# A change to a kernel

A Trainium2 kernel in Tile for eight cores. Each change is traced through the code before it is run; then its result is given, and at the end why.

## The inputs

From the reference program:

~~~python
D_MODEL = 1024
BATCH = 1
SEQ = 1024
DEPTH = 1
HEAD_DIM = 64
ATTN_HEADS = 8
ATTN_KV_HEADS = 2
ATTN_GROUP = ATTN_HEADS // ATTN_KV_HEADS
WINDOW = 128
ATTN_WIDTH = ATTN_HEADS * HEAD_DIM
ATTN_KV_WIDTH = ATTN_KV_HEADS * HEAD_DIM
RET_HEADS = 4
RET_HEAD_DIM = 128
RET_WIDTH = RET_HEADS * RET_HEAD_DIM
RET_CHUNK = 128
PEER_HEADS = 8
PEER_N_KEYS = 128
PEER_N_EXPERTS = PEER_N_KEYS * PEER_N_KEYS
PEER_QUERY_DIM = 256
PEER_HALF_DIM = PEER_QUERY_DIM // 2
PEER_TOPK = 16
PEER_BLOCK = 128
DEEPNORM_ALPHA = (2 * DEPTH) ** 0.25
DEEPNORM_BETA = (8 * DEPTH) ** -0.25
LN_EPS = 1e-5
GN_EPS = 1e-5
IN_SPLITS = (ATTN_WIDTH, ATTN_KV_WIDTH, ATTN_KV_WIDTH, RET_WIDTH, RET_WIDTH, RET_WIDTH, RET_WIDTH, D_MODEL, D_MODEL)
IN_WIDTH = sum(IN_SPLITS)
V_COLUMN_GROUPS = (2, 5)
kernel_name = "hybrid_swa_retention_peer_deepnorm"
_drawn_inputs = setup_float32
def setup_float32(seed: int = 0) -> dict:
    key = jax.random.key(0)
    ks = jax.random.split(key, 16)
    f32 = jnp.float32
    def normal(k, shape, scale):
        return jax.random.normal(k, shape, f32) * scale
    col_scale = np.concatenate([np.full((w,), DEEPNORM_BETA if i in V_COLUMN_GROUPS else 1.0, np.float32)
                                for i, w in enumerate(IN_SPLITS)])
    return {
        "x": normal(ks[0], (BATCH, SEQ, D_MODEL), 1.0),
        "w_in": normal(ks[1], (DEPTH, D_MODEL, IN_WIDTH), D_MODEL ** -0.5) * jnp.asarray(col_scale),
        "attn_sinks": normal(ks[2], (DEPTH, ATTN_HEADS), 0.5),
        "ret_gn_gain": 1.0 + normal(ks[3], (DEPTH, RET_WIDTH), 0.02),
        "w_attn_branch": normal(ks[4], (DEPTH, ATTN_WIDTH, D_MODEL), DEEPNORM_BETA * ATTN_WIDTH ** -0.5),
        "w_ret_branch": normal(ks[5], (DEPTH, RET_WIDTH, D_MODEL), DEEPNORM_BETA * RET_WIDTH ** -0.5),
        "w_out": normal(ks[6], (DEPTH, D_MODEL, D_MODEL), DEEPNORM_BETA * D_MODEL ** -0.5),
        "ln_mix_gain": 1.0 + normal(ks[7], (DEPTH, D_MODEL), 0.02),
        "ln_mix_bias": normal(ks[8], (DEPTH, D_MODEL), 0.02),
        "w_peer_query": normal(ks[9], (DEPTH, D_MODEL, PEER_HEADS * PEER_QUERY_DIM), D_MODEL ** -0.5),
        "peer_sub_keys": normal(ks[10], (DEPTH, 2, PEER_N_KEYS, PEER_HALF_DIM), PEER_HALF_DIM ** -0.5),
        "peer_down": normal(ks[11], (DEPTH, PEER_N_EXPERTS, D_MODEL), D_MODEL ** -0.5),
        "peer_up": normal(ks[12], (DEPTH, PEER_N_EXPERTS, D_MODEL), DEEPNORM_BETA),
        "ln_ffn_gain": 1.0 + normal(ks[13], (DEPTH, D_MODEL), 0.02),
        "ln_ffn_bias": normal(ks[14], (DEPTH, D_MODEL), 0.02),
    }
def setup_float32(seed=0):
    import zlib
    import numpy as np
    out = dict(_drawn_inputs(seed))
    spreads = {}
    factors = {'attn_sinks': 4.683, 'ret_gn_gain': 5.16, 'ln_ffn_gain': 2.741, 'ln_ffn_bias': 2.873}
    for name, (base, spread) in spreads.items():
        noise = np.random.default_rng([zlib.crc32(name.encode()), seed]).standard_normal(out[name].shape)
        drawn = base * np.exp(spread * noise) if base else spread * noise
        out[name] = __import__('jax').numpy.asarray(drawn.astype(out[name].dtype))
    for name, factor in factors.items():
        out[name] = (out[name] * factor).astype(out[name].dtype)
    return out
def setup_inputs():
    return {k: jnp.asarray(v).astype(jnp.bfloat16) for k, v in setup_float32(0).items()}
~~~

## The kernel

This version passes the check below. Parts that the changes do not touch are left out, as marked.

~~~python
import contextlib
import ml_dtypes
import numpy as np
import concourse.bass as bass
import concourse.tile as tile
from concourse import mybir
AF = mybir.ActivationFunctionType
ALU = mybir.AluOpType
AX = mybir.AxisListType
BF = mybir.dt.bfloat16
FH = mybir.dt.float16
F32 = mybir.dt.float32
U32 = mybir.dt.uint32
GRP = [list(range(8))]
ALPHA = 2.0 ** 0.25
EPS = 1e-5
def input_shard_spec():
    return {}
def _tables():
    h = np.arange(4, dtype=np.float64)
    lg = np.log1p(-(2.0 ** (-5.0 - h)))
    pos = np.arange(128, dtype=np.float64)
# ... lines 23 to 44 left out
    sel[p, 8 + p % 16] = 1.0
    return tab, w, nd.astype(ml_dtypes.bfloat16), blk, sel
def kernel(tc, ins, outs):
    nc = tc.nc
# ... lines 49 to 57 left out
    io_np = np.broadcast_to(np.arange(128)[:, None], (128, 16)).astype(np.float16).reshape(1, 2048)
    t_io = nc.inline_tensor(io_np.copy(), name="t_io")
    pairs = [a << 4 | b for a in range(4) for b in range(16)] + [a << 4 | b for a in range(4, 16) for b in range(4)]
    t_pos = nc.inline_tensor(np.array(list(range(128)) + pairs, dtype=np.uint32).reshape(1, 240), name="t_pos")
    NH = 3
    NS = 2
    NC = 8 - NH
    ND = 8 - NS
    x_d = ins["x"]
    win = ins["w_in"][0].rearrange("(k p) n -> p k n", p=128)
    pid = nc.sync.partition_id()
    V, S, G, T, D = nc.vector, nc.scalar, nc.gpsimd, nc.tensor, nc.sync
    with tc.sbuf_pool(name="c", bufs=1) as gp, \
         tc.tile_pool(name="dr", bufs=1, space=bass.MemoryType.DRAM) as dp, \
         tc.psum_pool(name="pq", bufs=1) as pq, \
         tc.manual_schedule(), contextlib.ExitStack() as es:
        es1 = contextlib.ExitStack()
        cp = es1.enter_context(tc.sbuf_pool(name="p1", bufs=1))
        def ps(dt=F32, shape=(128, 512)):
            return pq.tile(list(shape), dt, name="ps", tag="ps", bufs=7)
        ident = gp.tile([128, 128], BF, name="ident")
        xall = cp.tile([128, 8, 1024], BF, name="xall", tag="w16")
        pidS = S.partition_id()
        D.dma_start(out=xall[:, 0, :], in_=x_d[0, 0:128, :])
        D.dma_start(out=ident[:], in_=t_id[:, :])
        D.dma_start(out=xall[:, 1, :], in_=x_d[0, 128:256, :])
        winA = cp.tile([128, 8, 352], BF, name="winA", tag="winA")
        for eng, i, h in ((S, pidS, 0), (D, pid, 4)):
            eng.dma_start(out=winA[:, h:h + 4, :], in_=win[:, h:h + 4, bass.ds(i * 352, 352)])
        for b in range(2, 8):
            D.dma_start(out=xall[:, b, :], in_=x_d[0, b * 128:(b + 1) * 128, :])
        winB = cp.tile([128, 8, 256], BF, name="winB", tag="wB")
        D.dma_start(out=winB[:], in_=win[:, :, bass.ds(pid * 256 + 2816, 256)])
        identh = gp.tile([128, 128], FH, name="identh")
        D.dma_start(out=identh[:], in_=t_idh[:, :])
        tab3 = cp.tile([128, 3, 512], FH, name="tab3")
        D.dma_start(out=tab3[:], in_=t_tab[:, :, :, :].rearrange("p a h t -> p a (h t)"))
        nd = cp.tile([128, 256], BF, name="nd")
        D.dma_start(out=nd[:], in_=t_nd[bass.ds(pid, 1), :, :].rearrange("a p f -> (a p) f"))
        wts = cp.tile([128, 7, 4], FH, name="wts")
        D.dma_start(out=wts[:].rearrange("p m h -> p (m h)"), in_=t_w[bass.ds(pid, 1), :, :].rearrange("a p f -> (a p) f"))
        sink = cp.tile([128, 8], BF, name="sink")
        D.dma_start(out=sink[:], in_=ins["attn_sinks"][0:1, :].to_broadcast([128, 8]))
        gng = cp.tile([128, 512], BF, name="gng")
        D.dma_start(out=gng[:], in_=ins["ret_gn_gain"][0:1, :].to_broadcast([128, 512]))
        xc = cp.tile([128, 1024], BF, name="xc")
        D.dma_start(out=xc[:], in_=x_d[0, bass.ds(pid * 128, 128), :])
        lgr = cp.tile([16, 128], BF, name="lgr")
        D.dma_start(out=lgr[0:8, :], in_=ins["ln_mix_gain"][0].rearrange("(k p) -> k p", p=128))
        D.dma_start(out=lgr[8:16, :], in_=ins["ln_mix_bias"][0].rearrange("(k p) -> k p", p=128))
        sub = cp.tile([128, 2, 128], BF, name="sub")
        D.dma_start(out=sub[:], in_=ins["peer_sub_keys"][0].rearrange("a n d -> n a d"))
        wab = cp.tile([128, 4, 1024], BF, name="wab")
        D.dma_start(out=wab[:], in_=ins["w_attn_branch"][0].rearrange("(k p) n -> p k n", p=128))
        wrb = cp.tile([128, 4, 1024], BF, name="wrb")
# ... lines 113 to 115 left out
        mhalf = gp.tile([128, 8], F32, name="mhalf")
        V.memset(mhalf[:], -0.5)
        hsA = cp.tile([128, 9, 352], FH, name="hsA", tag="hsA")
        V.memset(hsA[:, 0, :], 0.0)
        hsB = cp.tile([128, 8, 256], FH, name="hsB")
        hA = cp.tile([128, 8, 352], FH, name="hA")
        hP = cp.tile([128, 8, 352], FH, name="hP")
        hB = cp.tile([128, 8, 256], FH, name="hB")
        ckv = cp.tile([128, 512], BF, name="ckv")
        ckva = cp.tile([128, 8, 512], BF, name="ckva", tag="ckva")
        x1T = gp.tile([128, 8, 128], FH, name="x1T")
        x1A = gp.tile([128, 8, 8, 128], FH, name="x1A", tag="x16")
        with tc.collective(replica_groups=GRP, shared_outs=[hA[:], hP[:], hB[:], ckva[:], x1A[:]], sems=5) as cc:
            xT = gp.tile([128, 8, 1024], BF, name="xT", tag="xT16")
            def tx(b):
                pt = ps(BF, (128, 8, 128))
                for k in range(8):
                    T.transpose(pt[:, k, :], xall[:, b, k * 128:(k + 1) * 128], ident[:])
                V.tensor_copy(xT[:, :, b * 128:(b + 1) * 128], pt[:])
            def mm_pe(b):
                p = ps()
                for k in range(8):
                    T.matmul(p[:, :256], xT[:, k, b * 128:(b + 1) * 128], winB[:, k, :], start=(k == 0), stop=(k == 7))
                return p
            def mm_b(b, eng):
                eng(hsB[:, b, :], mm_pe(b)[:, :256])
            tx(0)
            tx(1)
            for b in range(8):
# ... lines 145 to 147 left out
                for k in range(8):
                    T.matmul(p[:, :352], xT[:, k, b * 128:(b + 1) * 128], winA[:, k, :], start=(k == 0), stop=(k == 7))
                S.copy(hsA[:, b + 1, :], p[:, :352])
            for o, b0, sem in ((hA, 1, 0), (hP, 0, 4)):
                cc.remote_dma_broadcast_einops(o[:], hsA[:, b0:b0 + 8, :], remote_sem=cc.sems[sem], rearrange="R p S x -> S p R x")
# ... lines 153 to 157 left out
            idS = cp.tile([128, 8, 128], BF, name="idS")
            for h in range(8):
                V.tensor_scalar(idS[:, h, :], ident[:], 2.0 ** (-(h + 1)), None, op0=ALU.mult)
            nsk = cp.tile([128, 8], F32, name="nsk")
            V.tensor_scalar(nsk[:], sink[:], -1.0, None, op0=ALU.mult)
            mm_b(0, V.tensor_copy)
            kaT = cp.tile([128, 256], FH, name="kaT")
# ... lines 165 to 168 left out
            lgc = cp.tile([128, 16], F32, name="lgc")
            skT = gp.tile([128, 2, 128], BF, name="skT")
            S.copy(lgc[:], pt[:, 0, 0:16])
            S.copy(skT[:], pt[:, 1:3, :])
            mm_b(1, S.copy)
            mm_b(2, S.copy)
            qv = cp.tile([128, 4, 2, 64], FH, name="qv")
            V.tensor_copy(qv[:], fa[:, 0:512].rearrange("p (g m d) -> p m g d", g=2, m=4))
            kdec = cp.tile([128, 512], FH, name="kdec")
# ... lines 178 to 180 left out
            for m in range(4):
                T.transpose(pt[:, m, :], qv[:, m].rearrange("p g d -> p (g d)"), identh[:])
            T.transpose(pt[:, 4, :], fa[:, 512:640], identh[:])
            qaT = cp.tile([128, 4, 128], FH, name="qaT")
            S.mul(qaT[:], pt[:, 0:4, :], 0.125)
            pc = ps()
            for h in range(4):
                T.matmul(pc[:, h * 128:(h + 1) * 128], kdec[:, h * 128:(h + 1) * 128], vr[:, h * 128:(h + 1) * 128], start=True, stop=True)
            V.tensor_copy(ckv[:].rearrange("p (e h) -> p h e", h=4), pc[:].rearrange("p (h e) -> p h e", h=4))
            V.tensor_copy(kaT[:, 128:256], pt[:, 4, :])
# ... lines 191 to 196 left out
            wo = cp.tile([128, 8, 1024], BF, name="wo", tag="w16")
# ... lines 198 to 201 left out
            wqt = [gp.tile([128, 1, 2048], BF, name="wq%d" % q, tag="w4%d" % q) for q in range(4)]
            wqt += [gp.tile([128, 2, 2048], BF, name="wq%d" % q, tag="w8%d" % q) for q in range(2)]
            wq = [t[:, q, :] for t in wqt for q in range(t.shape[1])]
            def load_wq(ks):
                for k in ks:
                    D.dma_start(out=wq[k], in_=ins["w_peer_query"][0, k * 128:(k + 1) * 128, :])
# ... lines 208 to 213 left out
            qrT = cp.tile([128, 4, 128], FH, name="qrT")
            V.tensor_scalar(qrT[:], ptr[:, 0:4, :], 128.0 ** -0.5, None, op0=ALU.mult)
            krT = cp.tile([128, 4, 128], FH, name="krT")
            S.copy(krT[:], ptr[:, 4:8, :])
            fg = cp.tile([128, 512], F32, name="fg")
            G.tensor_tensor(fg[:], fa[:, 2304:2816], gng[:], op=ALU.mult)
            qrD = cp.tile([128, 4, 128], FH, name="qrD")
            G.tensor_tensor(qrD[:].rearrange("p h t -> p (h t)"), qrT[:].rearrange("p h t -> p (h t)"), tab3[:, 2, :], op=ALU.mult)
            mx = cp.tile([128, 8], F32, name="mx")
            nmx = cp.tile([128, 8], F32, name="nmx")
            pr = cp.tile([128, 8, 256], FH, name="pr", tag="pr")
            sums = cp.tile([128, 8], F32, name="sums")
# ... lines 226 to 247 left out
            esk = cp.tile([128, 8], F32, name="esk")
            V.tensor_tensor(esk[:], nmx[:], nsk[:], op=ALU.subtract)
            S.activation(esk[:], esk[:], AF.Exp)
            tg = cp.tile([128, 512], FH, name="tg")
# ... lines 252 to 258 left out
            rP = cp.tile([128, 4, 128], FH, name="rP")
# ... lines 260 to 262 left out
            rsum = cp.tile([128, 8], F32, name="rsum")
            V.reciprocal(rsum[:], sums[:])
            prT = cp.tile([128, 16, 128], FH, name="prT", tag="winA")
            gsil = cp.tile([128, 512], F32, name="gsil")
            pro = [ps(), ps()]
            def tr_pr(q4):
                p = ps(FH, (128, 8, 128))
                for j in range(8):
                    hd, s = (q4 * 8 + j) // 2, j % 2
                    T.transpose(p[:, j, :], pr[:, hd, s * 128:(s + 1) * 128], identh[:])
                S.copy(prT[:, q4 * 8:(q4 + 1) * 8, :], p[:])
# ... lines 274 to 281 left out
            st = cp.tile([128, 4, 6], F32, name="st")
            mv = cp.tile([128, 4, 2], F32, name="mv")
            rstd = cp.tile([128, 4], F32, name="rstd")
            rn = cp.tile([128, 512], F32, name="rn")
            ret = cp.tile([128, 512], FH, name="ret")
# ... lines 287 to 305 left out
            aT = cp.tile([128, 8, 128], FH, name="aT")
# ... lines 307 to 323 left out
            dst0 = cp.tile([128, 4, 1024], BF, name="dst0", tag="ckva")
# ... lines 325 to 327 left out
            lng = cp.tile([128, 1024], BF, name="lng")
            D.dma_start(out=lng[:], in_=ins["ln_mix_gain"][0:1, :].to_broadcast([128, 1024]))
            lnb = cp.tile([128, 1024], BF, name="lnb")
            D.dma_start(out=lnb[:], in_=ins["ln_mix_bias"][0:1, :].to_broadcast([128, 1024]))
            pos = gp.tile([128, 240], U32, name="pos")
            D.dma_start(out=pos[:], in_=t_pos[0:1, :].to_broadcast([128, 240]))
            attn = cp.tile([128, 8, 64], FH, name="attn")
# ... lines 335 to 337 left out
            th = cp.tile([128, 2, 1024], FH, name="th", tag="pr")
            tab = cp.tile([128, 2, 1024], FH, name="tab", tag="hsA")
            dwa = gp.tile([128, 8, 8, 128], BF, name="dwa", tag="xT16")
            dwT = [dwa[:, q] for q in range(8)]
            def trans_pe(src, tag="ps"):
                p = pq.tile([128, 8, 128], BF, name=tag, tag=tag, bufs=1 if tag == "sp" else 7)
                for k in range(8):
                    T.transpose(p[:, k, :], src[:, k * 128:(k + 1) * 128], ident[:])
                return p
            def trans(i, src, tag="ps"):
                S.copy(dwT[i], trans_pe(src, tag)[:])
            pa, pb = [ps(), ps()], [ps(), ps()]
            def branch(p, w, c0, hf):
                for c in range(4):
                    T.matmul(p[hf][:], aT[:, c0 + c, :], w[:, c, hf * 512:(hf + 1) * 512], start=(c == 0), stop=(c == 3))
# ... lines 353 to 365 left out
            mg = cp.tile([128, 1024], FH, name="mg")
            mgT = cp.tile([128, 8, 128], FH, name="mgT")
# ... lines 368 to 387 left out
            z1 = cp.tile([128, 1024], F32, name="z1", tag="wB")
            s6 = cp.tile([128, 4, 6], F32, name="s6")
# ... lines 390 to 393 left out
            m2 = cp.tile([128, 2], F32, name="m2")
            V.bn_aggr(m2[:], s6[:])
            r1 = cp.tile([128, 1], F32, name="r1")
            V.tensor_scalar(r1[:], m2[:, 1:2], EPS, None, op0=ALU.add)
            G.tensor_tensor(r1[:], r1[:], mhalf[:, 0:1], op=ALU.pow)
            nb = cp.tile([128, 1], F32, name="nb")
            V.scalar_tensor_tensor(nb[:], m2[:, 0:1], -1.0, r1[:], op0=ALU.mult, op1=ALU.mult)
            x1n = cp.tile([128, 1024], FH, name="x1n")
# ... lines 402 to 414 left out
        x1h = gp.tile([128, 1024], FH, name="x1h")
        G.tensor_tensor(x1h[:], x1n[:], lng[:], op=ALU.mult)
        G.tensor_tensor(x1h[:], x1h[:], lnb[:], op=ALU.add)
        blk = gp.tile([128, 128], F32, name="blk")
        gb2 = gp.tile([128, 2, 128], BF, name="gb2")
        sel = gp.tile([128, 24], FH, name="sel")
        x1p = gp.tile([128, 8, 128], FH, name="x1p")
        pk3 = gp.tile([128, 3, 8, 16], FH, name="pk3")
        pT = gp.tile([128, 3, 128], FH, name="pT")
        x1d = dp.tile([128, 1024], FH, name="x1d")
        qT = cp.tile([128, 16, 128], FH, name="qT", tag="wkv")
        hs_ = gp.tile([128, 16, 128], F32, name="hs_", tag="hs")
        def query(h):
            p = ps()
            for j in range(2):
                for k in range(8):
                    T.matmul(p[:, j * 128:(j + 1) * 128], wq[k][:, (h * 2 + j) * 128:(h * 2 + j + 1) * 128], x1T[:, k, :],
                             start=(k == 0), stop=(k == 7))
            S.copy(qT[:, h * 2:h * 2 + 2, :], p[:, 0:256].rearrange("p (a t) -> p a t", a=2))
        def score(h):
            p = ps()
            for j in range(2):
                T.matmul(p[:, j * 128:(j + 1) * 128], qT[:, h * 2 + j, :], skT[:, j, :], start=True, stop=True)
            V.scalar_tensor_tensor(hs_[:, h * 2:h * 2 + 2, :].bitcast(U32), p[:, 0:256].rearrange("p (a t) -> p a t", a=2).bitcast(U32),
                                   0xFFFFFF80, pos[:, 0:128].unsqueeze(1).to_broadcast([128, 2, 128]),
                                   op0=ALU.bitwise_and, op1=ALU.bitwise_or)
        hv = gp.tile([128, 16, 16], F32, name="hv")
        def top16(rows, vals):
            for r, v in zip(rows, vals):
                V.max(v[:, 0:8], r)
            for r, v in zip(rows, vals):
                V.match_replace(r, v[:, 0:8], r, -3e38)
            for r, v in zip(rows, vals):
                V.max(v[:, 8:16], r)
        def top_half(h):
            top16([hs_[:, h * 2 + u, :] for u in range(2)], [hv[:, h * 2 + u, :] for u in range(2)])
# ... lines 451 to 468 left out
        dwT += [t[:, q] for t in [gp.tile([128, 2, 8, 128], BF, name="dwT%d" % q, tag="w4%d" % q) for q in range(4)] for q in range(2)]
        es1.close()
        p2 = es.enter_context(tc.sbuf_pool(name="p2", bufs=1, reuse_waits="tile"))
        io = p2.tile([128, 128, 16], FH, name="io")
        act = p2.tile([128, 16, NC, 128], FH, name="act")
        uw = p2.tile([128, 16, 1024], BF, name="uw")
        grv = [p2.tile([128, 8, 256], FH, name="grv%d" % c) for c in range(ND)]
        yrv = [p2.tile([128, 8, 128], BF, name="yrv%d" % c, tag="yrv", bufs=ND - 1) for c in range(ND - 1)]
        yh = [p2.tile([128, 8, 64], BF, name="yh%d" % a) for a in range(2)]
        orb = p2.tile([128, 8, 256], BF, name="orb")
        orw = [orb[(c - ND) * 64:(c - ND + 1) * 64] for c in range(ND, 8)]
        orv = [t[0:64].bitcast(BF) for t in grv] + orw
        es3 = contextlib.ExitStack()
        p3 = es3.enter_context(tc.sbuf_pool(name="p3", bufs=1, reuse_waits="tile"))
        dst = []
        def load_down(q):
            t = p3.tile([128, 2, 1024], BF, name="dst%d" % q, tag="dst", bufs=3)
            D.dma_start(out=t[:], in_=dsrc[:, bass.ds(pid * 16 + 4 + q * 2, 2), :])
            dst.append(t)
        for q in range(3):
            load_down(q)
        def down(i, mid=None):
            for hf in range(2):
                if hf and mid:
                    mid()
                p = ps()
                for k in range(8):
                    T.matmul(p[:, 0:64 * NC], dwT[i][:, k, :], x1A[:, hf * 4:(hf + 1) * 4, k, 0:16 * NC],
                             start=(k == 0), stop=(k == 7))
                S.activation(act[:, i].rearrange("p c (r t) -> p r c t", r=8)[:, hf * 4:hf * 4 + 4],
                             p[:, 0:64 * NC].rearrange("p (r c t) -> p r c t", r=4, c=NC), AF.Gelu)
        hi = p3.tile([128, 16, 16], U32, name="hi")
        cand = p3.tile([128, 8, 112], F32, name="cand")
# ... lines 502 to 518 left out
        eiA = p2.tile([128, NH, 16], U32, name="eiA")
        gcA = p2.tile([128, NH, 16], F32, name="gcA")
        eiF = p3.tile([128, NH, 16], F32, name="eiF")
        pick = p3.tile([128, 2, NH, 8, 16], FH, name="pick")
        pv = identh[:, NC * 16:128].rearrange("p (c t) -> p c t", t=16).unsqueeze(2).to_broadcast([128, NH, 8, 16])
        G.tensor_copy(pick[:, 0], pv)
        G.tensor_scalar(pick[:, 1], pick[:, 0], 128.0, None, op0=ALU.mult)
        hk = lambda a: pk3[:, a].rearrange("p h k -> p (h k)")
        def own_head(o, p, cs):
            n = cs.stop - cs.start
            t = p3.tile([128, NH, 8, 16], F32, name="own", tag="own")
            V.tensor_tensor(t[:, cs], p[:, cs.start * 128:cs.stop * 128].rearrange("p (c h k) -> p c h k", c=n, h=8),
                            sel[:, 0:8].unsqueeze(1).unsqueeze(3).to_broadcast([128, n, 8, 16]), op=ALU.mult)
            r = o if o is gcA else eiF
            V.tensor_reduce(r[:, cs], t[:, cs].rearrange("p c h k -> p c k h"), axis=AX.X, op=ALU.add)
            if r is eiF:
                V.tensor_copy(o[:, cs], r[:, cs])
        def pick_index():
            p = ps()
            for c in range(NH):
                for a in range(2):
                    T.matmul(p[:, c * 128:(c + 1) * 128], pick[:, 1 - a, c].rearrange("p h t -> p (h t)"), hk(a),
                             start=(a == 0), stop=(a == 1))
            own_head(eiA, p, slice(0, 1))
            own_head(eiA, p, slice(1, NH))
        def pick_gate():
            p = ps()
            for c in range(NH):
                T.matmul(p[:, c * 128:(c + 1) * 128], pick[:, 0, c].rearrange("p h t -> p (h t)"), hk(2), start=True, stop=True)
            own_head(gcA, p, slice(0, NH))
        def step(i, mid=None):
            if i < 6:
                trans(4 + 2 * i, dst[i][:, 0, :])
                trans(5 + 2 * i, dst[i][:, 1, :])
                if i + 3 < 6:
                    load_down(i + 3)
            down(i, mid)
        tv = p3.tile([128, 8, 16], F32, name="tv")
        for h in range(0, 8, 2):
            top16([cand[:, h + u, :] for u in range(2)], [tv[:, h + u, :] for u in range(2)])
        gt = p3.tile([128, 8, 16], F32, name="gt")
        step(0)
        hie = gp.tile([128, 16, 16, 16], FH, name="hie", tag="hs")
        for a in range(2):
            G.tensor_copy(hie[:, a * 8:a * 8 + 8], hi[:].rearrange("p (h a) s -> p a h s", a=2)[:, a].unsqueeze(3).to_broadcast([128, 8, 16, 16]))
        step(1)
        step(2)
        usrc = ins["peer_up"][0].rearrange("(i j) d -> j i d", j=128)[:, bass.ds(pid * 16, 16), :]
        def load_up(b4):
            D.dma_start(out=uw[:, b4 * 4:(b4 + 1) * 4, :], in_=usrc[:, b4 * 4:(b4 + 1) * 4, :])
        for b4 in range(4):
            load_up(b4)
        ab = p3.tile([128, 2, 128], U32, name="ab")
# ... lines 572 to 574 left out
        abh = p3.tile([128, 2, 8, 16], FH, name="abh")
        V.tensor_copy(abh[:].rearrange("p a h k -> p a (h k)"), ab[:])
        oh = gp.tile([128, 16, 16, 16], FH, name="oh", tag="w80")
        abk = abh[:].rearrange("p a h k -> p (a h) k")
        for rs in (slice(0, 4), slice(4, 16)):
            V.tensor_tensor(oh[:, rs], abk[:, rs].unsqueeze(2).to_broadcast([128, rs.stop - rs.start, 16, 16]),
                            io[:, 0:16, :].unsqueeze(1).to_broadcast([128, rs.stop - rs.start, 16, 16]), op=ALU.is_equal)
        V.tensor_tensor(gt[:], tv[:], tv[:, :, 0:1].to_broadcast([128, 8, 16]), op=ALU.subtract)
        step(3)
        S.activation(gt[:], gt[:], AF.Tanh, scale=0.5)
        G.tensor_tensor(oh[:, 0:4], oh[:, 0:4], hie[:, 0:4], op=ALU.mult)
        V.tensor_tensor(oh[:, 4:16], oh[:, 4:16], hie[:, 4:16], op=ALU.mult)
        for w in (8, 4, 2):
            V.tensor_tensor(oh[:, :, 0:w, :], oh[:, :, 0:w, :], oh[:, :, w:2 * w, :], op=ALU.add)
        V.tensor_tensor(pk3[:, 0:2].rearrange("p a h k -> p (a h) k"), oh[:, :, 0, :], oh[:, :, 1, :], op=ALU.add)
        step(4)
        step(5, pick_index)
        gbuf = {}
        ring = []
        def gather(c, k, up_row):
            t = ring.pop(0)
            G.indirect_dma_start(out=t, out_offset=None, in_=ins["peer_up" if up_row else "peer_down"][0],
                                 in_offset=bass.IndirectOffsetOnAxis(ap=eiA[:, c - NC, k:k + 1], axis=0))
            if up_row:
                rows.append((c, k, t, slot[0]))
            else:
                gbuf[c, k] = t
        rows = []
        def more(tag, n=4):
            t = gp.tile([128, n, 1024], BF, name="gring_" + tag, tag=tag)
            ring.extend(t[:, q, :] for q in range(n))
        todo = [(c, k) for c in range(NC, 8) for k in range(16)]
        gq = [(c, k, False) for c, k in todo] + [(c, k, True) for c in range(ND, 8) for k in range(16)]
        slot = [-1]
        def feed(n):
            for _ in range(n):
                if gq and ring:
                    gather(*gq.pop(0))
        more("hs")
        feed(4)
        gq_ = p3.tile([128, 8, 16], F32, name="gq_")
        V.tensor_scalar(gq_[:], gt[:], -1.0, 1.0, op0=ALU.mult, op1=ALU.add)
        V.reciprocal(gq_[:], gq_[:])
        V.scalar_tensor_tensor(gt[:], gt[:], 1.0, gq_[:], op0=ALU.add, op1=ALU.mult)
        gs = p3.tile([128, 8], F32, name="gs")
        V.tensor_reduce(gs[:], gt[:], axis=AX.X, op=ALU.add)
        V.reciprocal(gs[:], gs[:])
        V.tensor_tensor(gt[:], gt[:], gs[:].unsqueeze(2).to_broadcast([128, 8, 16]), op=ALU.mult)
        V.tensor_copy(pk3[:, 2], gt[:])
        step(6)
        step(7)
        pick_gate()
        pt = ps(FH, (128, 8, 128))
        for a in range(3):
            T.transpose(pt[:, a, :], pk3[:, a].rearrange("p h k -> p (h k)"), identh[:])
        V.tensor_copy(pT[:], pt[:, 0:3, :])
        es3.close()
        p4 = es.enter_context(tc.sbuf_pool(name="p4", bufs=1, reuse_waits="tile"))
        with tc.collective(replica_groups=GRP, shared_outs=[t[:] for t in grv + yrv + yh + [orb]], sems=25) as cc:
            xr, gc, acc = {}, {}, {}
            for c in range(NC, 8):
                gc[c] = gcA[:, c - NC, :]
                cs = slice(c * 16, (c + 1) * 16)
                xr[c] = p4.tile([128, 1024], FH, name="xr%d" % c, tag="xr", bufs=2)
                D.dma_start(out=xr[c][:], in_=x1d[cs, :].unsqueeze(0).to_broadcast([8, 16, 1024]))
                acc[c] = p4.tile([128, 16], F32, name="acc%d" % c)
                V.memset(acc[c][:], 0.0)
            wd, spb, last = {}, {}, {}
            zrow = p4.tile([1, 128], FH, name="zrow")
            V.memset(zrow[:], 0.0)
            def spread(c):
                V.tensor_tensor(gl[c][:], gl[c][:], gc[c], op=ALU.mult)
                wd[c] = p4.tile([128, 16, 16], FH, name="wd%d" % c)
                V.tensor_tensor(wd[c][:], gl[c][:].unsqueeze(2).to_broadcast([128, 16, 16]),
                                sel[:, 8:24].unsqueeze(1).to_broadcast([128, 16, 16]), op=ALU.mult)
            def sparse_up(c, k, t):
                if k == 0:
                    spb[c] = pq.tile([128, 512], F32, name="sp", tag="sp", bufs=1)
                    T.matmul(spb[c][:, 0:128], identh[0:1, :], zrow[:], start=True, stop=False)
                for j in range(8):
                    T.matmul(spb[c][:, j * 16:(j + 1) * 16], t[:, j * 128:(j + 1) * 128], wd[c][:, k, :],
                             start=False, stop=(k == 15 and j == 7))
                ring.append(t)
                if k == 15:
                    ysb[c] = p4.tile([128, 128], FH, name="ysb", tag="ysb", bufs=1)
                    S.copy(ysb[c][:].rearrange("p (t j) -> p j t", j=8), spb.pop(c)[:, 0:128].rearrange("p (j t) -> p j t", j=8))
                    fs[c] = slot[0] + 1
            ysb, fs = {}, {c: 2 * c + 2 + (c < 3 or c == 5) for c in range(ND)}
            HOLD = 10
            def sparse(lag):
                n = 0
                while rows and n < 6 and len(rows) + len(gq) > HOLD and rows[0][3] <= slot[0] - lag and rows[0][0] in wd and done[rows[0][0]] + 2 <= slot[0]:
                    c, k, t, _ = rows.pop(0)
                    sparse_up(c, k, t)
                    n += 1
            def dot(c, k):
                t = gbuf.pop((c, k))
                ring.append(t)
                pd = p4.tile([128, 1024], FH, name="pd", tag="pd", bufs=3)
                if k % 8 == 7:
                    V.scalar_tensor_tensor(pd[:], t, 1.0, xr[c][:], op0=ALU.mult, op1=ALU.mult, accum_out=acc[c][:, k:k + 1])
                else:
                    V.tensor_tensor(pd[:], t, xr[c][:], op=ALU.mult)
                    S.activation(pd[:], pd[:], AF.Copy, accum_out=acc[c][:, k:k + 1])
            gl, Ls, pw = {}, {}, {}
            def weigh_gelu(c):
                gl[c] = p4.tile([128, 16], F32, name="gl", tag="gl", bufs=2)
                S.activation(gl[c][:], acc[c][:], AF.Gelu)
            def weigh_mask(c):
                V.tensor_tensor(gl[c][:], gl[c][:], gc[c], op=ALU.mult)
                Ls[c] = p4.tile([128, 8, 16], FH, name="L", tag="L", bufs=2)
                V.tensor_tensor(Ls[c][:], gl[c][:].unsqueeze(1).to_broadcast([128, 8, 16]),
                                sel[:, 0:8].unsqueeze(2).to_broadcast([128, 8, 16]), op=ALU.mult)
            def weigh_mm(c):
                pw[c] = ps()
                T.matmul(pw[c][:, 0:16], Ls.pop(c)[:].rearrange("p h k -> p (h k)"), sel[:, 8:24], start=True, stop=True)
            def weigh_put(c):
                V.tensor_copy(pT[:, 2, c * 16:(c + 1) * 16], pw.pop(c)[:, 0:16])
            AB = {}
            At = gp.tile([128, 2, 128, 16], FH, name="At", tag="w80")
            Bt = gp.tile([128, 2, 128, 16], FH, name="Bt", tag="w81")
            def onehot(c):
                A, B = At[:, c % 2], Bt[:, c % 2]
                ts_ = slice(c * 16, (c + 1) * 16)
                bc = lambda a: pT[:, a, ts_].unsqueeze(1).to_broadcast([128, 128, 16])
                V.tensor_tensor(A, io[:], bc(0), op=ALU.is_equal)
                V.tensor_tensor(A, A, bc(2), op=ALU.mult)
                V.tensor_tensor(B, io[:], bc(1), op=ALU.is_equal)
                AB[c] = (A, B)
            def gates(c):
                A, B = AB.pop(c)
                gs_ = p4.tile([128, 8, 16, 16], FH, name="gs_", tag="gs_", bufs=2)
                gv = gs_[:].rearrange("p r i t -> p (r i) t")
                for t4 in range(4):
                    p = ps()
                    for j in range(4):
                        t = t4 * 4 + j
                        T.matmul(p[:, j * 128:(j + 1) * 128], B[:, :, t], A[:, :, t], start=True, stop=True)
                    if c < NC:
                        S.copy(gv[:, :, t4 * 4:(t4 + 1) * 4], p[:].rearrange("p (t i) -> p i t", t=4))
                    else:
                        S.copy(gs_[:, :, t4 * 4:(t4 + 1) * 4, :], p[:].rearrange("p (t r i) -> p r t i", t=4, r=8))
                cc.remote_dma_broadcast_einops(grv[c][:], gs_[:].rearrange("p r i t -> p r (i t)"),
                                               remote_sem=cc.sems[c], rearrange="R p S x -> S p R x")
                cc.wait_inc(cc.sems[c], 16, acquire=[grv[c][:]])
            def mult(c, i0=0, i1=16):
                a = act[:, i0:i1, c, :].rearrange("p i (r t) -> p i r t", r=8)
                g = grv[c][:].rearrange("p r (i t) -> p i r t", i=16)[:, i0:i1]
                V.tensor_tensor(a, a, g, op=ALU.mult)
            ups = {}
            def fin_all(qs):
                if qs:
                    fin_mean(*qs)
                for q in qs:
                    fin_norm(q)
                    if slot[0] < 10 or q >= ND:
                        late.append(q)
                    else:
                        fin_out(q)
            def up(c, dh, mid):
                if dh == 0:
                    ups[c] = p4.tile([128, 1024], BF, name="part", tag="part", bufs=2)
                part = ups[c]
                n = 256 if c == ND - 1 and dh else 512
                w = lambda i: act[:, i, c, :] if c < NC else grv[c][:].rearrange("p r (t i) -> p (r t) i", i=16)[:, :, i]
                last = c == ND - 1
                uc = lambda i, d0: (uw[:, i, :].rearrange("p (c f) -> p c f", c=8)[:, :, d0 // 8:(d0 + n) // 8] if last
                                    else uw[:, i, d0:d0 + n])
                pw_ = part[:, dh * 512:dh * 512 + 512].rearrange("p (c f) -> p c f", c=8)
                for d0 in range(dh * 512, dh * 512 + 512, n):
                    p = ps()
                    for i in range(16):
                        if i == 6 and last and n == 512:
                            fin_all(mid)
                        T.matmul(p[:, 0:n], w(i), uc(i, d0), start=(i == 0), stop=(i == 15))
                    cp_ = S.copy if dh == 0 or d0 > 512 else V.tensor_copy
                    if last:
                        f0 = (d0 - dh * 512) // 8
                        cp_(pw_[:, :, f0:f0 + n // 8], p[:, 0:n].rearrange("p (c f) -> p c f", c=8))
                    else:
                        cp_(part[:, d0:d0 + n], p[:, 0:n])
                if last:
                    sem = cc.sems[24 if dh else 8 + c]
                    cc.remote_dma_broadcast_einops(yh[dh][:], part[:, dh * 512:dh * 512 + 512], remote_sem=sem,
                                                   rearrange="R (S t) (c f) -> S (t c) R f", sizes=dict(c=8))
# ... lines 760 to 762 left out
                elif dh:
                    cc.remote_dma_broadcast_einops(yrv[c][:], part[:], remote_sem=cc.sems[8 + c],
                                                   rearrange="R (S t) (c f) -> S (t c) R f", sizes=dict(c=8))
                    cc.wait_inc(cc.sems[8 + c], 16, acquire=[yrv[c][:]])
                if c < 5 or dh:
                    fin_all(mid)
            def half_z(a):
                c = ND - 1
                fr = slice(a * 64, a * 64 + 64)
                if a == 0:
                    fin[c] = {"z": p4.tile([128, 128], F32, name="z", tag="z", bufs=4),
                              "ss4": p4.tile([128, 4], F32, name="ss", tag="ss", bufs=4)}
                f = fin[c]
                if a == 0:
                    p = f["z"][:, fr]
                    V.tensor_reduce(p, yh[a][:].rearrange("p r f -> p f r"), axis=AX.X, op=ALU.add)
                else:
                    p = f["p"]
                V.scalar_tensor_tensor(f["z"][:, fr], x1p[:, c, fr], ALPHA, p, op0=ALU.mult, op1=ALU.add,
                                       accum_out=f["ss4"][:, 2 * a:2 * a + 1])
                sqh = p4.tile([128, 64], F32, name="sqh", tag="sqh", bufs=1)
                V.scalar_tensor_tensor(sqh[:], f["z"][:, fr], 1.0, f["z"][:, fr], op0=ALU.mult, op1=ALU.mult,
                                       accum_out=f["ss4"][:, 2 * a + 1:2 * a + 2])
            fin, late = {}, []
            def fin_sum(c):
                if c >= ND:
                    p = ps()
                    fin[c] = {"p": p[:, 0:64].bitcast(FH), "b": p}
                    T.transpose(fin[c]["p"], ysb[c][:], identh[:])
                    return
                if c in (2, 3, 4):
                    fin[c] = {}
                    return
                if c == ND - 1:
                    f, p = fin[c], ps()
                    f["b"], f["p"] = p, p[:, 0:64]
                    T.matmul(p[:, 128:130], blk[:], f["ss4"][:, 0:2], start=True, stop=False)
                    f["pm"] = p[:, 128:130]
                    p = ps()
                    f["p"] = p[:, 0:64]
                    for r in range(8):
                        T.matmul(f["p"], ident[:], yh[1][:, r, :], start=(r == 0), stop=(r == 7))
                    return
                p = ps()
                fin[c] = {"p": p[:, 0:128], "b": p}
                for r in range(8):
                    T.matmul(p[:, 0:128], ident[:], yrv[c][:, r, :], start=(r == 0), stop=(r == 7))
            def fin_z(c):
                f = fin[c]
                f["z"] = p4.tile([128, 128], F32, name="z", tag="z", bufs=4)
                sq = p4.tile([128, 128], F32, name="sq", tag="sq", bufs=1)
                pair = {2: 3, 3: 2, 4: 6, 6: 4}.get(c)
                if pair is not None and "ss4" in fin.get(pair, {}):
                    f["ss4"], f["at"] = fin[pair]["ss4"], 2
                else:
                    f["ss4"], f["at"] = p4.tile([128, 4], F32, name="ss", tag="ss", bufs=4), 0
                f["ss"] = f["ss4"][:, f["at"]:f["at"] + 2]
                if "p" not in f:
                    f["p"] = f["z"][:]
                    V.tensor_reduce(f["p"], yrv[c][:].rearrange("p r f -> p f r"), axis=AX.X, op=ALU.add)
                V.scalar_tensor_tensor(f["z"][:], x1p[:, c, :], ALPHA, f["p"], op0=ALU.mult, op1=ALU.add,
                                       accum_out=f["ss"][:, 0:1])
                V.scalar_tensor_tensor(sq[:], f["z"][:], 1.0, f["z"][:], op0=ALU.mult, op1=ALU.mult, accum_out=f["ss"][:, 1:2])
            def fin_mean(*cs):
                f0 = fin[cs[0]]
                p = (f0.get("b") or ps())[:, 128:132]
                T.matmul(p[:, 0:2 * len(cs)], blk[:], f0["ss4"][:, 0:2 * len(cs)], start=True, stop=True)
                for c in cs:
                    fin[c]["pm"] = p[:, fin[c]["at"]:fin[c]["at"] + 2]
            def fin_norm(c):
                f = fin[c]
                z, pm = f["z"], f["pm"]
                vr = f["vr"] = p4.tile([128, 1], F32, name="vr_", tag="vr_", bufs=4)
                V.tensor_scalar(vr[:], pm[:, 0:1], pm[:, 0:1], -EPS, op0=ALU.mult, op1=ALU.add)
                V.scalar_tensor_tensor(vr[:], pm[:, 1:2], 1.0, vr[:], op0=ALU.mult, op1=ALU.subtract)
                G.tensor_tensor(vr[:], vr[:], mhalf[:, 0:1], op=ALU.pow)
                V.scalar_tensor_tensor(z[:], z[:], pm[:, 0:1], gb2[:, 0, :], op0=ALU.subtract, op1=ALU.mult)
            def fin_out(c):
                f = fin.pop(c)
                z, vr = f["z"], f["vr"]
                ob = p4.tile([128, 128], BF, name="ob", tag="ob", bufs=2)
                V.scalar_tensor_tensor(ob[:], z[:], vr[:], gb2[:, 1, :], op0=ALU.mult, op1=ALU.add)
                cc.remote_dma_broadcast_einops(orv[c], ob[:], remote_sem=cc.sems[16 + c], repeat="R (q c) f -> S q R (c f)", sizes=dict(c=2))
                cc.wait_inc(cc.sems[16 + c], 16, acquire=[orv[c]])
                if c in (2, 3):
                    held.append(c)
                elif c != 6:
                    store(c, D)
                return ob
            def store(c, eng):
                eng.dma_start(out=out[0].flatten().rearrange("(r c q f) -> c q r f", r=8, c=8, q=64)[c], in_=orv[c])
            held = []
            done = {}
            def dots(n):
                for _ in range(n):
                    if todo and todo[0] in gbuf:
                        c, k = todo.pop(0)
                        dot(c, k)
                        if k == 15:
                            done[c] = slot[0]
            onehot(0)
            more("xT16", 8)
# ... lines 865 to 903 left out
            feed(4)
            for k in done:
                weigh_gelu(k)
            for s_ in range(12):
                slot[0] = s_
                c, dh = s_ // 2, s_ % 2
                for q in sorted(fs):
                    if s_ == fs[q] + 1:
                        fin_z(q)
                mid = [q for q in sorted(fs) if s_ == fs[q] + 1 + (q < 3)]
                if not dh and 1 <= c < NC - 1:
                    mult(c + 1)
                for k in done:
                    if k < ND and s_ == done[k] + 3:
                        weigh_put(k)
                dots(2)
                if s_ == 10:
                    spread(7)
                while late and s_ != 10:
                    fin_out(late.pop(0))
                if s_ == 1:
                    onehot(4)
                for k in list(done):
                    if k >= ND:
                        if s_ == done[k] + 1 and s_ < 10:
                            spread(k)
                        continue
                    if s_ == done[k] + 1:
                        weigh_mask(k)
                    if s_ == max(done[k], 0) + 6:
                        onehot(k)
                dots(1)
                if s_ == 11:
                    sparse(2)
                up(c, dh, mid)
                dots(1 - s_ % 2)
                feed(5 if s_ < 4 else 4 if s_ < 6 else 7)
                if s_ < 11:
                    sparse(3)
                if s_ in (0, 3):
                    gates(3 + s_ // 3)
                for k in list(done):
                    if s_ == done[k]:
                        weigh_gelu(k)
                    elif k < ND and s_ == done[k] + 2:
                        weigh_mm(k)
                    elif k < ND and s_ == max(done[k], 0) + 7:
                        gates(k)
                for q in sorted(fs, reverse=True):
                    if s_ == fs[q]:
                        fin_sum(q)
            def rest(n):
                for _ in range(n):
                    sparse_up(*rows.pop(0)[:3])
            for q in held:
                store(q, S)
            feed(len(gq))
            while late:
                fin_out(late.pop(0))
            assert rows and rows[0][0] == 7
            assert done[7] == 9
            rest(len(rows))
            fin_sum(5)
            fin_sum(7)
            half_z(1)
            T.matmul(fin[5]["pm"], blk[:], fin[5]["ss4"][:, 2:4], start=False, stop=True)
            fin_z(7)
            fin_mean(7)
# ... lines 972 to 975 left out
            last_ = p4.tile([1, 1], BF, name="last_")
            S.copy(last_[:], ob[0:1, 0:1])
            store(6, S)
~~~

## The check

Each version is built for the chip and then run in the instruction-level simulator with its race detector on. The run must end, and the outputs must be finite and agree with the reference within bounds. A version can fail by a data race, a semaphore race, a deadlock, NaN or inf, wrong values, a read of memory that it has not written, or a refusal by the build. The simulator fills memory that was never written with NaN and refuses most reads of bytes that still belong to an earlier tile. Tile gives a tile its slot at its first write; tiles of one tag take their slots in the order in which the code first writes them, while other ready work may be reordered; a deadlock over slots is found when the kernel is built.

## Change 1, to the kernel above

~~~diff
--- before.py
+++ after.py
@@ -69,12 +69,14 @@
     V, S, G, T, D = nc.vector, nc.scalar, nc.gpsimd, nc.tensor, nc.sync
     with tc.sbuf_pool(name="c", bufs=1) as gp, \
          tc.tile_pool(name="dr", bufs=1, space=bass.MemoryType.DRAM) as dp, \
-         tc.psum_pool(name="pq", bufs=1) as pq, \
+         contextlib.ExitStack() as eq, \
          tc.manual_schedule(), contextlib.ExitStack() as es:
+        pq = eq.enter_context(tc.psum_pool(name="pq", bufs=1))
+        banks = [7]
         es1 = contextlib.ExitStack()
         cp = es1.enter_context(tc.sbuf_pool(name="p1", bufs=1))
         def ps(dt=F32, shape=(128, 512)):
-            return pq.tile(list(shape), dt, name="ps", tag="ps", bufs=7)
+            return pq.tile(list(shape), dt, name="ps", tag="ps", bufs=banks[0])
         ident = gp.tile([128, 128], BF, name="ident")
         xall = cp.tile([128, 8, 1024], BF, name="xall", tag="w16")
         pidS = S.partition_id()
@@ -629,6 +631,9 @@
             T.transpose(pt[:, a, :], pk3[:, a].rearrange("p h k -> p (h k)"), identh[:])
         V.tensor_copy(pT[:], pt[:, 0:3, :])
         es3.close()
+        eq.close()
+        pq = es.enter_context(tc.psum_pool(name="pq2", bufs=1, reuse_waits="tile"))
+        banks[0] = 6
         p4 = es.enter_context(tc.sbuf_pool(name="p4", bufs=1, reuse_waits="tile"))
         with tc.collective(replica_groups=GRP, shared_outs=[t[:] for t in grv + yrv + yh + [orb]], sems=25) as cc:
             xr, gc, acc = {}, {}, {}
@@ -639,34 +644,45 @@
                 D.dma_start(out=xr[c][:], in_=x1d[cs, :].unsqueeze(0).to_broadcast([8, 16, 1024]))
                 acc[c] = p4.tile([128, 16], F32, name="acc%d" % c)
                 V.memset(acc[c][:], 0.0)
-            wd, spb, last = {}, {}, {}
-            zrow = p4.tile([1, 128], FH, name="zrow")
-            V.memset(zrow[:], 0.0)
+            wd, spb = {}, {}
+            for c in range(ND, 8):
+                wd[c] = p4.tile([128, 16, 32], FH, name="wd%d" % c)
+                G.memset(wd[c][:, :, 16:32], 0.0)
+            fold = p4.tile([128, 8, 16, 8], FH, name="fold")
+            G.memset(fold[:], 0.0)
+            for g in range(4):
+                G.tensor_copy(fold[g * 32:(g + 1) * 32, 0, :, 0], identh[g * 32:(g + 1) * 32, g * 32:g * 32 + 16])
+            for j in range(1, 8):
+                G.tensor_copy(fold[:, j, :, j], fold[:, 0, :, 0])
+            ready = set()
             def spread(c):
                 V.tensor_tensor(gl[c][:], gl[c][:], gc[c], op=ALU.mult)
-                wd[c] = p4.tile([128, 16, 16], FH, name="wd%d" % c)
-                V.tensor_tensor(wd[c][:], gl[c][:].unsqueeze(2).to_broadcast([128, 16, 16]),
+                ready.add(c)
+                V.tensor_tensor(wd[c][:, :, 0:16], gl[c][:].unsqueeze(2).to_broadcast([128, 16, 16]),
                                 sel[:, 8:24].unsqueeze(1).to_broadcast([128, 16, 16]), op=ALU.mult)
-            def sparse_up(c, k, t):
-                if k == 0:
-                    spb[c] = pq.tile([128, 512], F32, name="sp", tag="sp", bufs=1)
-                    T.matmul(spb[c][:, 0:128], identh[0:1, :], zrow[:], start=True, stop=False)
-                for j in range(8):
-                    T.matmul(spb[c][:, j * 16:(j + 1) * 16], t[:, j * 128:(j + 1) * 128], wd[c][:, k, :],
-                             start=False, stop=(k == 15 and j == 7))
-                ring.append(t)
-                if k == 15:
-                    ysb[c] = p4.tile([128, 128], FH, name="ysb", tag="ysb", bufs=1)
-                    S.copy(ysb[c][:].rearrange("p (t j) -> p j t", j=8), spb.pop(c)[:, 0:128].rearrange("p (j t) -> p j t", j=8))
+            def sparse_up(burst):
+                c, k0 = burst[0][:2]
+                if k0 == 0:
+                    spb[c] = [pq.tile([128, 512], F32, name="sp%d" % h, tag="sp%d" % h, bufs=1) for h in range(2)]
+                for h in range(2):
+                    for g, (_, k, t, _) in enumerate(burst):
+                        T.matmul(spb[c][h][g * 32:(g + 1) * 32, :], wd[c][:, k, :], t[:, h * 512:(h + 1) * 512],
+                                 start=(k0 == 0), stop=(k0 == 12))
+                ring.extend(t for _, _, t, _ in burst)
+                if k0 == 12:
+                    ysb[c] = p4.tile([128, 1024], FH, name="ysb", tag="ysb", bufs=1)
+                    for h, p in enumerate(spb.pop(c)):
+                        (V.tensor_copy if h else S.copy)(ysb[c][:, h * 512:(h + 1) * 512], p[:])
                     fs[c] = slot[0] + 1
             ysb, fs = {}, {c: 2 * c + 2 + (c < 3 or c == 5) for c in range(ND)}
-            HOLD = 10
+            HOLD = 8
             def sparse(lag):
-                n = 0
-                while rows and n < 6 and len(rows) + len(gq) > HOLD and rows[0][3] <= slot[0] - lag and rows[0][0] in wd and done[rows[0][0]] + 2 <= slot[0]:
-                    c, k, t, _ = rows.pop(0)
-                    sparse_up(c, k, t)
-                    n += 1
+                for _ in range(2):
+                    c = rows[0][0] if rows else 0
+                    if (len(rows) < 4 or len(rows) + len(gq) - 4 < HOLD or rows[3][3] > slot[0] - lag or c not in ready
+                            or done[c] + 2 > slot[0]):
+                        break
+                    sparse_up([rows.pop(0) for _ in range(4)])
             def dot(c, k):
                 t = gbuf.pop((c, k))
                 ring.append(t)
@@ -787,8 +803,10 @@
             def fin_sum(c):
                 if c >= ND:
                     p = ps()
-                    fin[c] = {"p": p[:, 0:64].bitcast(FH), "b": p}
-                    T.transpose(fin[c]["p"], ysb[c][:], identh[:])
+                    fin[c] = {"p": p[:, 0:128], "b": p}
+                    for j in range(8):
+                        T.matmul(p[:, 0:128], fold[:, j].rearrange("p t c -> p (t c)"), ysb[c][:, j * 128:(j + 1) * 128],
+                                 start=(j == 0), stop=(j == 7))
                     return
                 if c in (2, 3, 4):
                     fin[c] = {}
@@ -953,8 +971,8 @@
                     if s_ == fs[q]:
                         fin_sum(q)
             def rest(n):
-                for _ in range(n):
-                    sparse_up(*rows.pop(0)[:3])
+                for _ in range(n // 4):
+                    sparse_up([rows.pop(0) for _ in range(4)])
             for q in held:
                 store(q, S)
             feed(len(gq))
~~~

### Trace

1. The diff, hunk by hunk.
 - Pool header: `pq` moves into an ExitStack `eq`; `banks = [7]` feeds `bufs` of tag "ps".
 - After `es3.close()`: `eq.close()`, new pool "pq2" with `reuse_waits="tile"`, `banks[0] = 6`.
 - Sparse block: `zrow` and `last` go; `wd[c]` becomes [128,16,32] FH with columns 16:32 zeroed; new `fold` [128,8,16,8] FH; `ready` set; `sparse_up` takes a burst of four rows and writes two PSUM tiles, tags "sp0" and "sp1"; `ysb` grows to [128,1024]; `HOLD` 10 to 8; `sparse` takes at most two bursts.
 - `fin_sum` for c >= ND: eight accumulating matmuls with `fold` replace one transpose.
 - `rest` consumes four rows per trip.

2. PSUM banks. Before: "ps" 7 plus "sp" 1 is 8. The old pool keeps "sp" because `trans_pe(src, "sp")` can name it, one bank. After: 6 + sp0 + sp1 = 8 banks of [128,512] F32, 2 KiB each. This fits exactly once pq is released.

3. Does the closure `ps` see the new pool? `pq` is assigned twice in `kernel`, and `ps`, `trans_pe` and `sparse_up` read it as a free variable, so after the rebinding they take pq2. `banks[0]` is read at the call. `trans_pe` has bufs 7 for tag "ps", but every visible call (`trans` in `step`) comes before the close. The hidden lines 865 to 903 might call it; nothing printed does so.

4. Are tiles of the old pool still read after `eq.close()`? `pt` is consumed by `V.tensor_copy(pT[:], pt[:, 0:3, :])` before the close. `pick_gate` consumes its p inside. `down` consumes its own. With `reuse_waits="tile"`, as p2, p3 and p4 use it, a new tile waits on the old tiles over its bytes. The stack order needs a look: `eq` is entered before `es`, and the PSUM pool closes while p2 and gp remain open, but those are SBUF pools; PSUM has only pq at that time. pq2 enters `es`, entered later than `eq`, so at exit `es` unwinds pq2 and then `eq` is already empty. The order closes.

5. Partition placement. Burst member g writes `spb[c][h][g * 32:(g + 1) * 32, :]` with lhsT `wd[c][:, k, :]` [128,32] and rhs `t[:, h * 512:(h + 1) * 512]` [128,512]. Output is 32 × 512 fp32, one bank, start partition 0/32/64/96. The Trainium skill's page on TensorE allows exactly these column tiles, and different column tiles may share a bank. K is 128 rows, so no differing row tiles. Mixed dtypes: wd is FH and t is BF; the old code paired t BF stationary with wd FH moving, both 2-byte, so the pair stays the same kinds with sides exchanged.

6. Accumulation. First burst k0 = 0: start=True for g = 0..3, each clearing bank × its own quadrant only. For k0 = 4 and 8 start=False, and k0 = 12 stop=True. The zero region is the bank × written quadrants per the Trainium skill's PSUM page, so g = 1 does not clear g = 0. All 32 partitions are written, as wd columns 16:32 are zero: partitions 16..31 get finite zeros provided t is finite. Bursts align to fours: `gq` has 16 entries per c in k order for c = 6, 7; `rows` is appended in that order and consumed in fours, so k0 is 0, 4, 8, 12 and never straddles a c.

7. Does spb survive between c = 6 and c = 7? c = 7 takes "sp0" at its first write, after c = 6's copies on S and V were emitted in the k0 == 12 branch. bufs=1 makes T wait on those copies; they depend on no later T work. Similarly ysb bufs=1: c = 7's copies wait on `fin_sum(6)`'s reads, emitted at s_ == fs[6]. fs[6] = slot+1 is reached within the loop if burst 12 of c = 6 runs at slot ≤ 10. Does it?

8. Timing of row consumption. `done[7] == 9` is asserted in unchanged text. dots per slot and feeds depend on ring size. Total gathers: todo 48 (c = 5, 6, 7) + 32 up rows = 80. Up rows pop when `feed` has ring slots. HOLD: old, loop while total > 10 left before each pop, leaving 10; new, requires total-4 >= 8, total initially 32, so five or six bursts leave 12 or 8: 32-24 = 8 exactly. Six bursts: four of c = 6 and two of c = 7 inside the loop, the remaining 8 rows by `rest`: two bursts, k0 = 8 and 12. The end needs `rows[0][0] == 7` and c = 6's last burst at slot ≤ 9.

9. Is the ring deep enough? A burst of four requires four gathered up rows held at once while dots also hold. Ring pieces: "hs" 4 and "xT16" 8 visible, others in hidden lines. Old popping freed singly up to 6; the new frees in fours up to 8 per call. Rows land in order, and dots end at slot 9 (done[7] == 9), so c = 6 rows must be gathered while dots run. At `feed(len(gq))` after the loop, `feed` stops when ring is empty; leftover 8 rows need at most 8 slots, of which all dots are finished. Since len(rows)+len(gq) is 8 or more, rows fill provided the ring holds them: 12 visible. If consumption stalled, rows left would exceed and `rows[0][0] == 7` assertion would refuse. The counts depend on feeds in 865 to 903, left out. Feeds per slot 5,5,5,5,4,4,7,... are ample: 38 through slot 6, on top of prior gathers. The condition `rows[3][3] <= slot - 3` makes each burst wait for a gather three slots old; done[6] follows about slot 5 at 3.5 dots per slot, so bursts of c = 6 may begin at slot 7 or 8, and two per call end c = 6 by slot 9. That supports fs[6] ≤ 10 or so.

10. Fin ordering for c = 6. If burst 12 runs at slot 8, fs[6] = 9: `fin_sum(6)` at slot 9, `fin_z(6)` at 10, shared ss4 with 4. If it runs at slot 9, fs[6] = 10, fin_z at slot 11. The old code ended c = 6 likewise within these slots at six rows per call (16 rows need three calls); the new takes two. So an earlier finish is possible, not a later one by rate, though the rows[3] gate may delay by one. `fin_norm`'s gate sends q >= ND to `late`.

11. `fin_sum` values. ysb[g*32+t, d] is the partial over k of group g, t in 0..15. fold[p, j, t, c] = 1 if p%32 == t and c == j. lhsT for j is [128, (t c)=128], rhs ysb[:, j*128:...]. Result at partition t*8+j, column f: sum over g of ysb[g*32+t, j*128+f]. The dense path sends `S (t c) R f`, partition t*8+c, the same layout. The old path: ysb[p=f, t*8+j] transposed gives partition t*8+j, column f. Equal. Fold build: identh[g*32:.., g*32:g*32+16] gives rows p%32 = t ones; rows 16..31 zero. `f["b"]` columns 128:132 remain beyond 0:128, written by fin_mean with start=True after the sum stopped; data is not cleared. `fin[7]["p"]` was a bitcast FH view, now F32, read by `x1p * ALPHA + p`, one PSUM input.

12. Pool ops on partition offsets: G.tensor_copy from partitions 32g to 32g, SBUF both, start quadrant equal. `G.memset(fold)` then copies, ordered by Tile. p4 growth: wd doubles by 2 × 512 B = 1 KiB, fold 2 KiB, ysb 2 KiB from 256 B; total about 4.5 KiB per partition. The p3 area was freed, while hidden tiles prevent a total.

13. Six "ps" slots instead of seven. Longest-held: fin_sum results held from slot fs to fin_out/fin_norm; e.g. fin 0 at p from slot 3 through 4 or 5. At the tail: fin[5] holds "p" and "pm" in two banks, fin[7] one, fin[4]'s mean shared with 6's bank. While held, `up` uses one and `gates` one at a time, so even four held leave two. A deadlock needs a held bank whose reader follows a sixth later allocation: fin_sum(6) at slot 9, read by fin_z at 10 and fin_norm in the same slot's up; between is one bank of up, later weigh and gates none. pw allocated at done+2, read at done+3 before `up`, after at most one gates (four banks) and a fin_sum: pw + 4 + 1 = 6, the next allocation after `weigh_put`. With four gate banks retiring independently this closes.

14. Weighing. Values, bank shapes, quadrant clearing and layout all hold. The riskiest access is the start=True matmul into four quadrants of one bank; it closes by per-quadrant zero regions and full 32-partition writes. What remains open is space and the slot schedule in left-out lines. The forecast is a pass.

Verdict before the run: it passes the check (chance of passing: 69 in 100).

### Result

The version was refused by the build.

~~~text
ValueError: Not enough space for pool "p4" with 32.34375 kb per partition, max_allocated=0 in MemoryType.SB. There was 27.9375 kb per partition left
Pool allocated at kernel.py:711
~~~

## Trying a fix

Pool "p4" asks for 32.34375 KiB where 27.9375 are left: 4,512 bytes too many. The printed p4 tiles, each padded to 32 bytes, give exactly 33,120 bytes; before the change they gave 28,512, so 96 were spare. The change adds 1,024 for wd, 2,048 for fold and 1,792 for ysb, less zrow's 256. A repair must find 4,512 bytes. ysb[6] follows every dot on xr[6], so it can take an xr slot. x1T is likely dead once queries end and holds 2,048 bytes, as fold needs. Only c = 5 makes an L; sqh and sq are both unread scratch. Two neighbours are secured: fs[6] = 9 would leave fin[4]'s pm columns unwritten, and the Pool copies into fold start at different partitions.

~~~diff
--- before.py
+++ after.py
@@ -126,5 +126,5 @@
         ckv = cp.tile([128, 512], BF, name="ckv")
         ckva = cp.tile([128, 8, 512], BF, name="ckva", tag="ckva")
-        x1T = gp.tile([128, 8, 128], FH, name="x1T")
+        x1T = gp.tile([128, 8, 128], FH, name="x1T", tag="x1w")
         x1A = gp.tile([128, 8, 8, 128], FH, name="x1A", tag="x16")
         with tc.collective(replica_groups=GRP, shared_outs=[hA[:], hP[:], hB[:], ckva[:], x1A[:]], sems=5) as cc:
@@ -649,8 +649,9 @@
                 wd[c] = p4.tile([128, 16, 32], FH, name="wd%d" % c)
                 G.memset(wd[c][:, :, 16:32], 0.0)
-            fold = p4.tile([128, 8, 16, 8], FH, name="fold")
+            fold = gp.tile([128, 8, 16, 8], FH, name="fold", tag="x1w")
             G.memset(fold[:], 0.0)
-            for g in range(4):
-                G.tensor_copy(fold[g * 32:(g + 1) * 32, 0, :, 0], identh[g * 32:(g + 1) * 32, g * 32:g * 32 + 16])
+            G.tensor_copy(fold[:, 0, :, 0], identh[:, 0:16])
+            for g in range(1, 4):
+                G.tensor_tensor(fold[:, 0, :, 0], fold[:, 0, :, 0], identh[:, g * 32:g * 32 + 16], op=ALU.add)
             for j in range(1, 8):
                 G.tensor_copy(fold[:, j, :, j], fold[:, 0, :, 0])
@@ -671,8 +672,8 @@
                 ring.extend(t for _, _, t, _ in burst)
                 if k0 == 12:
-                    ysb[c] = p4.tile([128, 1024], FH, name="ysb", tag="ysb", bufs=1)
+                    ysb[c] = p4.tile([128, 1024], FH, name="ysb", tag="xr", bufs=2)
                     for h, p in enumerate(spb.pop(c)):
                         (V.tensor_copy if h else S.copy)(ysb[c][:, h * 512:(h + 1) * 512], p[:])
-                    fs[c] = slot[0] + 1
+                    fs[c] = max(slot[0] + 1, 10)
             ysb, fs = {}, {c: 2 * c + 2 + (c < 3 or c == 5) for c in range(ND)}
             HOLD = 8
@@ -699,5 +700,5 @@
             def weigh_mask(c):
                 V.tensor_tensor(gl[c][:], gl[c][:], gc[c], op=ALU.mult)
-                Ls[c] = p4.tile([128, 8, 16], FH, name="L", tag="L", bufs=2)
+                Ls[c] = p4.tile([128, 8, 16], FH, name="L", tag="L", bufs=1)
                 V.tensor_tensor(Ls[c][:], gl[c][:].unsqueeze(1).to_broadcast([128, 8, 16]),
                                 sel[:, 0:8].unsqueeze(2).to_broadcast([128, 8, 16]), op=ALU.mult)
@@ -797,5 +798,5 @@
                 V.scalar_tensor_tensor(f["z"][:, fr], x1p[:, c, fr], ALPHA, p, op0=ALU.mult, op1=ALU.add,
                                        accum_out=f["ss4"][:, 2 * a:2 * a + 1])
-                sqh = p4.tile([128, 64], F32, name="sqh", tag="sqh", bufs=1)
+                sqh = p4.tile([128, 64], F32, name="sqh", tag="sq", bufs=1)
                 V.scalar_tensor_tensor(sqh[:], f["z"][:, fr], 1.0, f["z"][:, fr], op0=ALU.mult, op1=ALU.mult,
                                        accum_out=f["ss4"][:, 2 * a + 1:2 * a + 2])
~~~

The savings are 2,048 for ysb, 2,048 for fold, 256 for L and 256 for sqh, so p4 returns to 28,512 of 28,608 bytes. The shared slots have readers emitted before their next writer, as far as printed. The new risks are a left-out late use of x1T, the reopened PSUM pool with six "ps" banks, which no build has yet proved, and the last burst of c = 6 coming after slot 9. These keep the outcome uncertain, though a pass is more likely. Chance of passing: 66 in 100.

The patched version passed the check.

The run confirms that p4 now fits and that the shared slots, `x1w` included, build and check clean; nothing was run on a chip. The patch cures the fault for the check. The try guessed that `x1T` was dead, which rests on left-out lines. It gives up L's unused second buffer and the separate slots of `fold`, `ysb` and `sqh`. Neither the floor of 10 in `fs[c]` nor the whole-range Pool adds was tested alone, so neither is shown necessary.

## Why change 1 failed

The rule comes from the message: a pool must fit in what earlier pools leave, and that is settled when the kernel is built. Before the change only the 96 spare bytes protected these lines. Moving `fold` and `ysb` out of space of their own frees 4096 bytes, and with one of the small cuts 4352, still short. The patch therefore needs all four savings, while the wider `wd` stays.

On a chip. The build refuses this version, so no program exists and nothing reaches a chip.

The trace in hindsight. Step 12 went wrong. It reached the growth, "total about 4.5 KiB", then closed with "hidden tiles prevent a total", which was assumed. The room could be bounded too. The printed tiles of `p2` come to 98688 bytes (uw 32768, grv 24576, act 20480 the largest). Those of `gp` come to 85536, counting each tag once. The Trainium skill's SBUF page gives about 208 KiB usable, 212992 bytes. That leaves at most about 28768 for p4, and an unseen tile could only reduce the room. Step 14 then listed space as open and still forecast a pass.

Step 9 also miscounted: feeds of 5, 5, 5, 5, 4, 4, 7 make 35 through slot 6, not 38. Step 10 took an earlier end of c = 6 as harmless, with "shared ss4 with 4". Since `fs[4]` is 10, `fin_z(4)` runs at slot 11, so a `fin_z(6)` at slot 10 finds no "ss4" in `fin[4]`. At slot 11 `fin_z(4)` would then take 6's `ss4` with "at" 2, while `fin_mean(4)` writes only columns 0:2 and `pm` reads 2:4. Only `fs[6]` = 10 brings both into one `fin_mean(4, 6)`. The patched version would raise an earlier value to 10.

The gate on q >= ND stands in `fin_all`, not in `fin_norm`. Step 13's "fin[4]'s mean shared with 6's bank" is also wrong, because `fin[4]` has no "b" and `fin_mean` then takes a new `ps()` bank. The patched version passes with the reopened PSUM pool and its six "ps" banks.

To carry over. When a change widens or adds tiles in an SBUF pool, add up every SBUF pool open at the same time by tag and `bufs` with 32-byte padding, and set the sum against about 208 KiB. Tiles in left-out lines can only make the sum larger, so a printed sum that already overflows decides the case.
